# A change to a kernel

A Trainium2 kernel in Tile for eight cores. Each change is traced through the code before it is run; then its result is given, and at the end why.

## The inputs

From the reference program:

~~~python
D_MODEL = 1024
BATCH = 1
SEQ = 256
DEPTH = 1
MOBA_HEADS = 8
MOBA_HEAD_DIM = 64
MOBA_WIDTH = MOBA_HEADS * MOBA_HEAD_DIM
MOBA_BLOCK = 256
MOBA_TOPK = 3
MOBA_QCHUNK = 16
HGRN_HEADS = 4
HGRN_EXPAND = 128
HGRN_HEAD_DIM = 128
HGRN_WIDTH = HGRN_HEADS * HGRN_EXPAND
HGRN_CHUNK = 64
IN_SIZES = (MOBA_WIDTH, MOBA_WIDTH, MOBA_WIDTH,
            HGRN_WIDTH, HGRN_WIDTH, HGRN_WIDTH, HGRN_WIDTH,
            D_MODEL, D_MODEL)
IN_COLS = sum(IN_SIZES)
PEER_HEADS = 8
PEER_NKEYS = 128
PEER_EXPERTS = PEER_NKEYS * PEER_NKEYS
PEER_KEY_DIM = 128
PEER_HALF = PEER_KEY_DIM // 2
PEER_TOPK = 16
PEER_TOKEN_CHUNK = 512
DEEPNORM_ALPHA = (2.0 * DEPTH) ** 0.25
DEEPNORM_BETA = (8.0 * DEPTH) ** -0.25
LN_EPS = 1e-5
RMS_EPS = 1e-6
kernel_name = "hybrid_moba_hgrn2_peer_deepnorm_adaln"
F32 = jnp.float32
_drawn_inputs = setup_float32
def setup_float32(seed: int = 0) -> dict:
    key = jax.random.key(0)
    ks = jax.random.split(key, 20)
    D, L = D_MODEL, DEPTH
    n = jax.random.normal
    return {
        'x': n(ks[0], (BATCH, SEQ, D), F32),
        'c': n(ks[1], (BATCH, D), F32),
        'w_ada': n(ks[2], (L, D, 6 * D), F32) * (0.5 * D ** -0.5),
        'b_ada': n(ks[3], (L, 6 * D), F32) * 0.01,
        'w_in': n(ks[4], (L, D, IN_COLS), F32) * D ** -0.5,
        'w_branch_a': n(ks[5], (L, MOBA_WIDTH, D), F32) * (MOBA_WIDTH ** -0.5 * DEEPNORM_BETA),
        'w_branch_b': n(ks[6], (L, HGRN_WIDTH, D), F32) * (HGRN_WIDTH ** -0.5 * DEEPNORM_BETA),
        'w_out': n(ks[7], (L, D, D), F32) * (D ** -0.5 * DEEPNORM_BETA),
        'hgrn_lb': 1.0 + 0.1 * n(ks[8], (L + 1, HGRN_WIDTH), F32),
        'hgrn_norm_g': 1.0 + 0.01 * n(ks[9], (L, HGRN_WIDTH), F32),
        'ln1_g': 1.0 + 0.01 * n(ks[10], (L, D), F32),
        'ln1_b': 0.01 * n(ks[11], (L, D), F32),
        'peer_wq': n(ks[12], (L, D, PEER_HEADS * PEER_KEY_DIM), F32) * D ** -0.5,
        'peer_subkeys': n(ks[13], (L, PEER_HEADS, 2, PEER_NKEYS, PEER_HALF), F32) * PEER_HALF ** -0.5,
        'peer_u': n(ks[14], (L, PEER_EXPERTS, D), F32) * D ** -0.5,
        'peer_v': n(ks[15], (L, PEER_EXPERTS, D), F32) * DEEPNORM_BETA,
        'ln2_g': 1.0 + 0.01 * n(ks[16], (L, D), F32),
        'ln2_b': 0.01 * n(ks[17], (L, D), F32),
    }
def setup_float32(seed=0):
    import zlib
    import numpy as np
    out = dict(_drawn_inputs(seed))
    spreads = {}
    factors = {'b_ada': 5.304,
     'hgrn_lb': 23.841,
     'hgrn_norm_g': 200.0,
     'ln1_g': 66.909,
     'ln1_b': 66.349,
     'ln2_g': 194.414,
     'ln2_b': 188.271,
     'w_branch_a': 2.78}
    for name, (base, spread) in spreads.items():
        noise = np.random.default_rng([zlib.crc32(name.encode()), seed]).standard_normal(out[name].shape)
        drawn = base * np.exp(spread * noise) if base else spread * noise
        out[name] = __import__('jax').numpy.asarray(drawn.astype(out[name].dtype))
    for name, factor in factors.items():
        out[name] = (out[name] * factor).astype(out[name].dtype)
    return out
def setup_inputs():
    return {k: jnp.asarray(v).astype(jnp.bfloat16) for k, v in setup_float32(0).items()}
~~~

## The kernel

This version passes the check below.

~~~python
import numpy as np
import ml_dtypes
import concourse.bass as bass
import concourse.tile as tile
from concourse import mybir
from concourse.kernels.custom_comms.mesh import (
    tile_mesh_allgather_device,
    tile_mesh_alltoall_device,
    tile_mesh_reducescatter_device,
)
ACT = mybir.ActivationFunctionType
OP = mybir.AluOpType
AX = mybir.AxisListType
BF = mybir.dt.bfloat16
F32 = mybir.dt.float32
U32 = mybir.dt.uint32
G = [list(range(8))]
ALPHA = 2.0 ** 0.25
NOSYNC = mybir.DependencyInfo(mybir.DependencyClass.NoSync, mybir.DependencyReason.DATA)
SYNC = mybir.DependencyInfo(mybir.DependencyClass.Sync, mybir.DependencyReason.DATA)
ALL = ("core_a", "core_b", "hbm")
SEGS = ((0, 1, 16), (1, 1, 8), (2, 2, 5), (4, 4, 3), (8, 8, 1))
ENG = {mybir.EngineType.PE, mybir.EngineType.SP, mybir.EngineType.Activation, mybir.EngineType.DVE, mybir.EngineType.Pool}
PEP = (3,)
START = [int(v) for v in np.cumsum([0] + [c * n for _, c, n in SEGS])]
NC_ = START[-1]
def input_shard_spec():
    return {
        "c": (None, ALL),
        "w_ada": (None, ALL, None),
        "w_branch_a": (None, None, ALL),
        "w_branch_b": (None, None, ALL),
        "w_out": (None, None, ALL),
        "hgrn_lb": (None, ("core_a", "core_b")),
        "hgrn_norm_g": (None, ALL),
        "peer_u": (None, ALL, None),
        "peer_v": (None, ALL, None),
    }
def _consts():
    c = np.zeros((128, 3, 128), np.float32)
    c[:, 0] = np.eye(128)
    c[:, 1] = np.arange(128)[None, :]
    s = np.arange(128)[:, None]
    t = np.arange(128)[None, :]
    c[:, 2] = ((s // 64) == (t // 64)) & (s <= t)
    d = np.zeros((128, 8, 8), np.float32)
    d[:] = (np.arange(128)[:, None] // 16 == np.arange(8)[None])[:, :, None]
    bias = np.zeros((8, 128, 384), np.float32)
    q = np.arange(128)[:, None]
    for h in range(8):
        sl = 2.0 ** -(h + 1)
        for off, qt, nk in ((0, 0, 128), (128, 1, 256)):
            dist = (q + 128 * qt) - np.arange(nk)[None, :]
            bias[h, :, off:off + nk] = np.where(dist >= 0, -sl * dist, -1e30)
    bf = ml_dtypes.bfloat16
    return (np.concatenate([c.reshape(128, -1), d.reshape(128, -1)], 1).astype(bf),
            bias.reshape(1024, 384).astype(bf),
            np.repeat(np.eye(8, dtype=np.float32), 128, axis=0))
def kernel(tc, ins, outs):
    nc = tc.nc
    V, S, P, T = nc.vector, nc.scalar, nc.gpsimd, nc.tensor
    cst_np, bias_np, sel_np = _consts()
    sel_d = nc.inline_tensor(sel_np, name="sel_np")
    cst_d = nc.inline_tensor(cst_np, name="cst_np")
    bias_d = nc.inline_tensor(bias_np, name="bias_np")
    with tc.sbuf_pool(name="sb", bufs=1) as sb, \
            tc.sbuf_pool(name="wk", bufs=2) as wk, \
            tc.psum_pool(name="pt", bufs=2) as pt, \
            tc.psum_pool(name="pm", bufs=2) as pm, \
            tc.psum_pool(name="pa", bufs=4) as pa, \
            tc.manual_schedule(engines=ENG):
        def st(name, shape, dt=F32, tag=None):
            return sb.tile(shape, dt, name=name, tag=tag or name)
        def tr():
            return pt.tile([128, 1024], BF, name="trp", tag="tr")
        def ptf():
            return pt.tile([128, 512], F32, name="trx", tag="tr")
        def mm():
            return pm.tile([128, 512], F32, name="mmp", tag="mm")
        def acc():
            return pa.tile([128, 512], F32, name="accp", tag="acc")
        cT = st("cT", [128, 1], BF)
        nc.sync.dma_start(out=cT[:], in_=ins["c"][0:1, :].rearrange("a p -> p a"))
        wada = st("wada", [128, 5120], BF, "big12")
        wadc = st("wadc", [128, 1024], BF)
        S.dma_start(out=wada[:, 0:2048], in_=ins["w_ada"][0, :, 0:2048])
        xn = st("xn", [128, 2, 1024], BF)
        prm = [st("prm%d" % i, [n, 128], BF) for i, n in enumerate((64, 32))]
        for t in prm:
            V.memset(t[:], 0.0)
        nc.sync.dma_start(out=prm[0][0:48, :], in_=ins["b_ada"][0].rearrange("(r p) -> r p", p=128))
        nc.sync.dma_start(out=prm[0][48:50, :], in_=ins["hgrn_lb"][:, :])
        nc.sync.dma_start(out=prm[0][50:51, 0:64], in_=ins["hgrn_norm_g"][:, :])
        S.dma_start(out=xn[:], in_=ins["x"][0].rearrange("(a p) d -> p a d", p=128))
        cst = st("cst", [128, 448], BF)
        nc.sync.dma_start(out=cst[:], in_=cst_d[:, :])
        S.preload_act_table_set("natural_log_exp_and_others")
        pid = nc.sync.partition_id()
        ident = cst[:, 0:128]
        iota = cst[:, 128:256]
        hmask = cst[:, 256:384]
        hbm = cst[:, 384:448].rearrange("p (h t) -> p h t", h=8)
        ones = st("ones", [128, 128], BF)
        V.memset(ones[:], 1.0)
        onef = st("onef", [128, 128], BF)
        V.memset(onef[:], 1.0 / 1024)
        eps_r = st("eps_r", [128, 1])
        V.memset(eps_r[:], 1e-6)
        eps_l = st("eps_l", [128, 1])
        V.memset(eps_l[:], 1e-5)
        rst = st("rst", [128, 256])
        V.memset(rst[:], 1.0)
        V.memset(rst[:].rearrange("p (n t) -> p n t", n=4)[:, :, 0:1], 0.0)
        bulk = []
        def dep(later, earlier):
            tc.add_manual_dep(later.ins, earlier.ins.name, SYNC, reason="load order")
        def bload(out, in_, depth=5):
            i = nc.sync.dma_start(out=out, in_=in_)
            if len(bulk) >= depth:
                dep(i, bulk[-depth])
            bulk.append(i)
            return i
        win = st("win", [128, 8, 960], BF, "big15")
        wsrc = ins["w_in"][0]
        def wload(col, off, n):
            bload(win[:, :, col:col + n], wsrc[:, bass.ds(off, n)].rearrange("(k p) n -> p k n", p=128))
        p64 = pid * 64
        p128 = pid * 128
        ph = (pid // 2) * 128
        po = (pid // 2) * 256 + 64 - p64
        def hload(kh, col, off, depth=4):
            return bload(win[:, 4 * kh:4 * kh + 4, col:col + 128],
                  wsrc[512 * kh:512 * kh + 512, bass.ds(off, 128)].rearrange("(k p) n -> p k n", p=128), depth)
        hload(0, 576, 2048 + ph)
        def sig(dst, ps):
            S.activation(dst, ps, ACT.Exp, scale=-1.0)
            S.activation(dst, dst, ACT.Ln, bias=1.0)
            S.activation(dst, dst, ACT.Exp, scale=-1.0)
        def warm(n):
            ps = mm()
            for _ in range(n):
                T.matmul(ps[:, 0:128], ones[:], ones[:], start=True, stop=True)
        e0 = st("e0", [128, 1])
        sig(e0[:], cT[:])
        cs = st("cs", [128, 1])
        chl = st("chl", [128, 2], BF)
        V.tensor_tensor(chl[:, 0:1], cT[:], e0[:], OP.mult)
        V.tensor_tensor(cs[:], cT[:], e0[:], OP.mult)
        V.tensor_tensor(chl[:, 1:2], cs[:], chl[:, 0:1], OP.subtract)
        adaT = st("adaT", [128, 48])
        pin = {}
        def ada_part(j0, j1, nm):
            n = j1 - j0
            ps = mm()
            for j in range(j0, j1):
                T.matmul(ps[:, 2 * (j - j0):2 * (j - j0) + 2], wada[:, 128 * j:128 * j + 128] if j < 40 else wadc[:, 128 * j - 5120:128 * j - 4992], chl[:], start=True, stop=True)
            part = st("adap" + nm, [128, n])
            pin[nm] = V.tensor_reduce(part[:], ps[:, 0:2 * n].rearrange("p (j a) -> p j a", a=2), AX.X, OP.add)
            got = st("adag" + nm, [128, 8, n])
            tile_mesh_allgather_device(tc, got[:], part[:], "R p f -> S p R f", replica_groups=G, stream="ada" + nm)
            return got
        def ada_sum(got, j0, j1):
            V.tensor_reduce(adaT[:, j0:j1], got[:].rearrange("p s j -> p j s"), AX.X, OP.add)
        warm(20)
        got = ada_part(0, 16, "a")
        dep(hload(1, 576, 2048 + ph), pin["a"])
        hload(0, 448, 1536 + ph)
        hload(1, 448, 1536 + ph)
        wload(192, 3072 + p64, 64)
        wload(256, p64, 64)
        wload(320, 512 + p64, 64)
        bias = st("bias", [128, 384], BF)
        bload(bias[:], bias_d[bass.ds(p128, 128), :])
        wload(0, 2560 + p64, 64)
        wload(64, 2560 + po, 64)
        wload(384, 1024 + p64, 64)
        for i, nm in enumerate(("ln1_g", "ln1_b", "ln2_g", "ln2_b")):
            nc.sync.dma_start(out=prm[1][8 * i:8 * i + 8, :], in_=ins[nm][0].rearrange("(r p) -> r p", p=128))
        wload(704, 3584 + p128, 128)
        wload(832, 4608 + p128, 128)
        wab = st("wab", [128, 8, 128], BF)
        bload(wab[0:64], ins["w_branch_b"][0].rearrange("(s p) n -> p s n", p=64))
        bload(wab[64:128], ins["w_branch_a"][0].rearrange("(s p) n -> p s n", p=64))
        bload(wada[:, 2048:3584], ins["w_ada"][0, :, 2048:3584])
        bload(wada[:, 3584:5120], ins["w_ada"][0, :, 3584:5120])
        xc = st("xc", [128, 2, 128], BF)
        bload(xc[:], ins["x"][0, :, bass.ds(p128, 128)].rearrange("(a p) d -> p a d", p=128))
        sel = st("sel", [128, 8])
        bload(sel[:], sel_d[bass.ds(p128, 128), :])
        usrc = ins["peer_u"][0].rearrange("(l e) (q d) -> q e l d", e=32, q=4)
        uns = [None] * 8
        ub = []
        usx = st("usx", [128, 2, 8, 256], BF)
        def uload(i, n=1, depth=None, qs=range(4), gate=None):
            if i in (2, 3, 4, 5):
                un = ub[0][:, i - 2:i - 2 + n]
            else:
                un = usx[:, i % 2:i % 2 + n]
            if i in PEP:
                for l in (2 * i, 2 * i + 1):
                    bload(un[:, 0, 4 * (l % 2):4 * (l % 2) + 4].rearrange("p b d -> p (b d)"), ins["peer_u"][0, 128 * l:128 * l + 128, :], 3)
            else:
                for q in qs:
                    b = bload(un[32 * q:32 * q + 32].rearrange("p n b d -> p (n b) d"), usrc[q][:, 8 * i:8 * i + 8 * n, :], depth or 5 - n)
                    if gate is not None:
                        dep(b, gate)
                        gate = None
            for m in range(n):
                uns[i + m] = un[:, m]
        wout = st("wout", [128, 8, 128], BF)
        bload(wout[:], ins["w_out"][0].rearrange("(k p) n -> p k n", p=128), 5)
        sk = st("sk", [128, 8, 128], BF)
        for h in range(0, 8, 4):
            bload(sk[:, h:h + 4].rearrange("n h d -> n h d"), ins["peer_subkeys"][0, h:h + 4].rearrange("h p n d -> n h p d"), 4 if h == 0 else 2)
        uload(0, 1, 6)
        uload(1, 1, 6, range(2))
        iotaE = st("iotaE", [128, 128, 8], BF)
        P.tensor_copy(iotaE[:], iota.unsqueeze(2).to_broadcast([128, 128, 8]))
        hT = st("hT", [128, 8, 256], BF)
        KS = ((0, 1, 2, 3), (4, 5, 6), (7,))
        tx = [tr(), tr(), None]
        warm(6)
        tx[2] = pm.tile([128, 256], BF, name="mmx", tag="mm")
        prmT = st("prmT", [128, 84])
        ptv = pa.tile([128, 1024], BF, name="ptv", tag="acc")
        T.transpose(ptv[:, 0:64], prm[0][:], ident[0:64, 0:64])
        V.tensor_copy(prmT[:, 0:51], ptv[:, 0:51])
        for i, ks in enumerate(KS):
            for kk_, k in enumerate(ks):
                for a in range(2):
                    T.transpose(tx[i][:, 256 * kk_ + 128 * a:256 * kk_ + 128 * a + 128], xn[:, a, 128 * k:128 * k + 128], ident)
        ada_sum(got, 0, 16)
        V.scalar_tensor_tensor(adaT[:, 8:16], adaT[:, 8:16], 1.0, prmT[:, 8:16], OP.add, OP.add)
        V.tensor_tensor(adaT[:, 0:8], adaT[:, 0:8], prmT[:, 0:8], OP.add)
        warm(7)
        for i, ks in enumerate(KS):
            for kk_, k in enumerate(ks):
                src = tx[i][:, 256 * kk_:256 * kk_ + 256]
                if i != 1:
                    V.tensor_scalar(hT[:, k, :], src, adaT[:, 8 + k:9 + k], adaT[:, k:k + 1], OP.mult, OP.add)
                else:
                    S.activation(hT[:, k, :], src, ACT.Identity, bias=adaT[:, k:k + 1], scale=adaT[:, 8 + k:9 + k])
        lb = st("lb", [128, 3])
        V.tensor_tensor(lb[:, 0:1], prmT[:, 48:49], prmT[:, 49:50], OP.subtract)
        sig(lb[:, 0:1], lb[:, 0:1])
        V.tensor_scalar(lb[:, 1:2], lb[:, 0:1], -1.0, 1.0, OP.mult, OP.add)
        V.tensor_scalar(lb[:, 2:3], lb[:, 0:1], 1.0, None, OP.subtract)
        uth = [st("ut%d" % i, [128, 8, 4, 256], BF) for i in range(2)]
        def utr(l):
            V.transpose(uth[l // 8][:, l % 8].bitcast(F32).rearrange("p c (b e) -> p b c e", b=4),
                        uns[l // 2][:, 4 * (l % 2):4 * (l % 2) + 4].bitcast(F32).rearrange("p b (c d) -> p b c d", c=4))
        def utp(l):
            t_ = tr()
            src = uns[l // 2][:, 4 * (l % 2):4 * (l % 2) + 4].rearrange("p q (c i a) -> p q c i a", c=4, a=2)
            for k in range(8):
                for q in range(4):
                    T.transpose(t_[32 * q:32 * q + 32, 128 * k:128 * k + 128], src[:, q, k // 2, :, k % 2], ident, tile_position=(0, 32 * q))
            S.activation(uth[l // 8][:, l % 8].rearrange("p c e -> p (c e)"), t_[:], ACT.Copy)
        KORD = (0, 4, 1, 5, 2, 3, 6, 7)
        def projT(ps, col, m):
            for k in KORD:
                T.matmul(ps, win[:, k, col:col + m], hT[:, k, :], start=(k == 0), stop=(k == 7))
        p_f, p_q, p_n, p_gq = acc(), acc(), acc(), acc()
        projT(p_f[:, 0:256], 576, 128)
        projT(p_gq[:, 0:256], 192, 128)
        p_k = mm()
        projT(p_k[64:128, 0:256], 320, 64)
        projT(p_q[:, 0:256], 448, 128)
        f = st("f", [128, 256])
        sig(f[:], p_f[:, 0:256])
        lf = st("lf", [128, 256])
        S.activation(lf[:], f[:], ACT.Ln, bias=lb[:, 0:1], scale=lb[:, 1:2])
        kk = st("kk", [128, 256])
        qk = st("qk", [128, 2, 256], BF)
        V.tensor_scalar(qk[64:128, 0, :], p_gq[64:128, 0:256], 0.125, None, OP.mult)
        V.tensor_scalar(kk[:], f[:], lb[:, 2:3], lb[:, 1:2], OP.mult, OP.add)
        S.activation(qk[64:128, 1, :], p_k[64:128, 0:256], ACT.Copy)
        b = st("b", [128, 256])
        V.tensor_tensor_scan(b[:], rst[:], lf[:], 0.0, OP.mult, OP.add)
        b3 = b[:].rearrange("p (n t) -> p n t", n=4)
        dl = st("dl", [128, 4, 64])
        V.tensor_tensor(dl[:], b3[:, :, 63:64].to_broadcast([128, 4, 64]), b3, OP.subtract)
        dr = st("dr", [128, 4, 64])
        V.tensor_tensor(dr[:], b3, b3[:, :, 32:33].to_broadcast([128, 4, 64]), OP.subtract)
        drf = dr[:].rearrange("p n t -> p (n t)")
        e1 = st("e1", [128, 256])
        e2 = st("e2", [128, 256])
        e3 = st("e3", [128, 256])
        e4 = st("e4", [128, 256])
        qd = st("qd", [128, 256], BF)
        kd = st("kd", [128, 256], BF)
        qi = st("qi", [128, 256], BF)
        kl = st("kl", [128, 256], BF)
        dec = st("dec", [128, 4])
        qs_ = st("qs_", [128, 256])
        S.activation(e4[:], dl[:].rearrange("p n t -> p (n t)"), ACT.Exp)
        S.activation(e2[:], drf, ACT.Exp, scale=-1.0)
        S.activation(qs_[:], p_q[:, 0:256], ACT.Exp, scale=-1.0)
        S.activation(qs_[:], qs_[:], ACT.Ln, bias=1.0)
        V.tensor_tensor(kl[:], kk[:], e4[:], OP.mult)
        V.tensor_tensor(kd[:], kk[:], e2[:], OP.mult)
        ivn = st("ivn", [128, 2, 192], BF)
        for a in range(2):
            for k in range(8):
                T.matmul(p_n[:, 256 * a:256 * a + 128], hT[:, k, 128 * a:128 * a + 128], win[:, k, 0:128], start=(k == 0), stop=(k == 7))
            for k in range(8):
                T.matmul(p_n[:, 256 * a + 128:256 * a + 192], hT[:, k, 128 * a:128 * a + 128], win[:, k, 384:448], start=(k == 0), stop=(k == 7))
        tkl = tr()
        for a in range(2):
            T.transpose(tkl[:, 128 * a:128 * a + 128], kl[:, 128 * a:128 * a + 128], ident)
        p_sc = mm()
        segs = ((0, 0, 128), (1, 128, 256))
        for a, off, n in segs:
            T.matmul(p_sc[:, off:off + n], qk[64:128, 0, 128 * a:128 * a + 128], qk[64:128, 1, 0:n], start=(a == 0), stop=False)
        for a, off, n in segs:
            T.matmul(p_sc[:, off:off + n], ident, bias[:, off:off + n], start=False, stop=(a == 1))
        S.activation(ivn[:], p_n[:].rearrange("p (a n) -> p a n", a=2)[:, :, 0:192], ACT.Copy)
        S.activation(dec[:], b3[:, :, 63], ACT.Exp)
        S.activation(qs_[:], qs_[:], ACT.Exp, scale=-1.0)
        S.activation(e1[:], drf, ACT.Exp)
        kln = st("kln", [128, 256], BF)
        V.tensor_copy(kln[:], tkl[:, 0:256])
        Sb = st("Sb", [128, 3, 128], BF)
        Sf = st("Sf", [128, 128])
        sd0 = st("sd0", [128, 128])
        p_d = (acc(), acc())
        for n in range(3):
            h0 = 64 * (n % 2)
            a = n // 2
            T.matmul(p_d[n % 2][:, 64 * n:64 * n + 128] if n != 1 else p_d[1][:, 0:128], kln[h0:h0 + 64, 128 * a:128 * a + 128], ivn[h0:h0 + 64, a, 0:128], start=True, stop=True)
        warm(6)
        mx = st("mx", [128, 2])
        sm = st("sm", [128, 2])
        pr = st("pr", [128, 384], BF)
        V.tensor_tensor(qs_[:], p_q[:, 0:256], qs_[:], OP.mult)
        V.tensor_tensor(qd[:], qs_[:], e1[:], OP.mult)
        S.activation(e3[:], b[:], ACT.Exp)
        S.activation(Sb[:, 0, :], p_d[0][:, 0:128], ACT.Copy)
        for a, off, n in segs:
            V.tensor_reduce(mx[:, a:a + 1], p_sc[:, off:off + n], AX.X, OP.max, negate=True)
        P.tensor_tensor(qi[:], qs_[:], e3[:], OP.mult)
        V.tensor_scalar(sd0[:], p_d[0][:, 0:128], dec[:, 1:2], None, OP.mult)
        V.tensor_tensor(Sf[:], sd0[:], p_d[1][:, 0:128], OP.add)
        for a, off, n in segs:
            S.activation(pr[:, off:off + n], p_sc[:, off:off + n], ACT.Exp, bias=mx[:, a:a + 1], accum_out=sm[:, a:a + 1])
        S.activation(Sb[:, 1, :], Sf[:], ACT.Copy)
        V.scalar_tensor_tensor(Sb[:, 2, :], Sf[:], dec[:, 2:3], p_d[0][:, 128:256], OP.mult, OP.add)
        p_a = mm()
        for a in range(2):
            T.matmul(p_a[:, 128 * a:128 * a + 128], kd[:, 128 * a:128 * a + 128], qd[:, 128 * a:128 * a + 128], start=True, stop=True)
        p_ga = ptf()
        projT(p_ga[:, 0:256], 704, 128)
        am = wk.tile([128, 2, 128], BF, name="am")
        V.scalar_tensor_tensor(am[:], p_a[:, 0:256].rearrange("p (a t) -> p a t", a=2), 3e38,
                               hmask.unsqueeze(1).to_broadcast([128, 2, 128]), OP.min, OP.mult)
        warm(8)
        gs = st("gs", [64, 256])
        S.activation(gs[:], p_gq[0:64, 0:256], ACT.Exp, scale=-1.0)
        S.activation(gs[:], gs[:], ACT.Ln, bias=1.0)
        S.activation(gs[:], gs[:], ACT.Exp, scale=-1.0)
        V.reciprocal(sm[:], sm[:])
        for a, off, n in segs:
            V.tensor_scalar(pr[:, off:off + n], pr[:, off:off + n], sm[:, a:a + 1], None, OP.mult)
        p_o = acc()
        for a in range(2):
            T.matmul(p_o[:, 128 * a:128 * a + 128], ivn[:, a, 0:128], am[:, a], start=True, stop=False)
            for n in (2 * a, 2 * a + 1):
                if n:
                    T.matmul(p_o[:, 64 * n:64 * n + 64], Sb[:, n - 1, :], qi[:, 64 * n:64 * n + 64], start=False, stop=(n % 2 == 1))
        osq = st("osq", [128, 256], BF)
        S.activation(osq[:], p_o[:, 0:256], ACT.Square)
        tp = tr()
        for i in range(3):
            T.transpose(tp[:, 128 * i:128 * i + 128], pr[:, 128 * i:128 * i + 128], ident)
        V.scalar_tensor_tensor(gs[:], p_gq[0:64, 0:256], prmT[0:64, 50:51], gs[:], OP.mult, OP.mult)
        pT = st("pT", [128, 384], BF)
        V.tensor_copy(pT[:], tp[:, 0:384])
        p_s = mm()
        T.matmul(p_s[:, 0:256], ones[:], osq[:], start=True, stop=True)
        warm(5)
        p_gb = acc()
        p_y = acc()
        T.matmul(p_y[64:128, 0:128], ivn[:, 0, 128:192], pT[:, 0:128], start=True, stop=True)
        T.matmul(p_y[64:128, 128:256], ivn[:, 0, 128:192], pT[:, 128:256], start=True, stop=False)
        T.matmul(p_y[64:128, 128:256], ivn[:, 1, 128:192], pT[:, 256:384], start=False, stop=True)
        projT(p_gb[:, 0:256], 832, 128)
        rs = st("rs", [64, 256])
        S.activation(rs[:], p_s[0:64, 0:256], ACT.Ln, bias=eps_r[0:64], scale=1.0 / 128)
        S.activation(rs[:], rs[:], ACT.Exp, scale=-0.5)
        yab = st("yab", [128, 256], BF)
        V.tensor_tensor(gs[:], p_o[0:64, 0:256], gs[:], OP.mult)
        S.activation(yab[64:128, :], p_y[64:128, 0:256], ACT.Copy)
        V.tensor_tensor(yab[0:64, :], rs[:], gs[:], OP.mult)
        yall = st("yall", [128, 8, 256], BF)
        tile_mesh_allgather_device(tc, yall[:], yab[:], "R p f -> S p R f", replica_groups=G)
        sga = st("sga", [128, 256])
        sgb = st("sgb", [128, 256])
        sig(sga[:], p_ga[:, 0:256])
        sig(sgb[:], p_gb[:, 0:256])
        got = ada_part(16, 40, "b")
        xoT = st("xoT", [128, 256], F32, "rst")
        xtp = tr()
        for a in range(2):
            T.transpose(xtp[:, 128 * a:128 * a + 128], xc[:, a, :], ident)
        T.transpose(xtp[:, 256:288], prm[1][:], ident[0:32, 0:32])
        V.tensor_scalar(xoT[:], xtp[:, 0:256], ALPHA, None, OP.mult)
        V.tensor_copy(prmT[:, 52:84], xtp[:, 256:288])
        warm(10)
        p_b = acc()
        p_a2 = acc()
        for s in range(8):
            T.matmul(p_b[:, 0:256], wab[0:64, s, :], yall[0:64, s, :], start=(s == 0), stop=(s == 7))
        for s in range(8):
            T.matmul(p_a2[:, 0:256], wab[64:128, s, :], yall[64:128, s, :], start=(s == 0), stop=(s == 7))
        t_ = tr()
        for h in range(8):
            T.transpose(t_[:, 128 * h:128 * h + 128], sk[:, h, :], ident)
        skT = st("skT", [128, 8, 128], BF)
        S.activation(skT[:].rearrange("p h n -> p (h n)"), t_[:], ACT.Copy)
        V.tensor_tensor(sgb[:], sgb[:], p_b[:, 0:256], OP.mult)
        V.tensor_tensor(sga[:], sga[:], p_a2[:, 0:256], OP.mult)
        mix = st("mix", [128, 256], BF)
        mixi = V.tensor_tensor(mix[:], sga[:], sgb[:], OP.add)
        mall = st("mall", [128, 8, 256], BF, "xn")
        tile_mesh_allgather_device(tc, mall[:], mix[:], "R p f -> S p R f", replica_groups=G)
        wq = st("wq", [128, 8, 1024], BF, "big16")
        wqsrc = ins["peer_wq"][0].rearrange("(k p) n -> p k n", p=128)
        uload(1, 1, 6, range(2, 4), mixi)
        for k in range(3):
            bload(wq[:, k, :], wqsrc[:, k, :], 5)
        warm(26)
        ada_sum(got, 16, 40)
        V.tensor_tensor(adaT[:, 16:40], adaT[:, 16:40], prmT[:, 16:40], OP.add)
        gt1 = st("gt1", [128, 9])
        V.tensor_tensor(gt1[:, 0:8], adaT[:, 16:24], sel[:], OP.mult)
        V.tensor_reduce(gt1[:, 8:9], gt1[:, 0:8], AX.X, OP.add)
        LN1G, LN1B, LN2G, LN2B = (prmT[:, 52 + 8 * i:60 + 8 * i] for i in range(4))
        gm = st("gm", [128, 8])
        bm = st("bm", [128, 8])
        V.tensor_scalar(adaT[:, 32:40], adaT[:, 32:40], 1.0, None, OP.add)
        V.tensor_tensor(gm[:], LN1G, adaT[:, 32:40], OP.mult)
        V.tensor_tensor(bm[:], LN1B, adaT[:, 32:40], OP.mult)
        V.tensor_tensor(bm[:], bm[:], adaT[:, 24:32], OP.add)
        for l in range(2):
            utr(l)
        p_out = acc()
        for k in range(8):
            T.matmul(p_out[:, 0:256], wout[:, k, :], mall[:, k, :], start=(k == 0), stop=(k == 7))
        osend = st("osend", [128, 8, 32], F32, "e1")
        osi = V.scalar_tensor_tensor(osend[:].rearrange("p r t -> p (r t)"), p_out[:, 0:256], gt1[:, 8:9], xoT[:], OP.mult, OP.add)
        orecv = st("orecv", [128, 8, 32], F32, "e2")
        tile_mesh_alltoall_device(tc, orecv[:], osend[:], replica_groups=G)
        for k in range(3, 8):
            i = bload(wq[:, k, :], wqsrc[:, k, :], 4)
            if k == 3:
                dep(i, osi)
        ubig = st("ubig", [128, 4, 8, 256], BF, "big15")
        ub.append(ubig)
        uload(2)
        uload(3)
        bload(wadc[:], ins["w_ada"][0, :, 5120:6144], 5)
        uload(4, 2)
        for l in range(2, 4):
            utr(l)
        uload(6, 2)
        vt = st("vt", [128, 16, 1024], BF)
        vsrc = ins["peer_v"][0].rearrange("(l p) d -> p l d", p=128)
        for l in range(16):
            bload(vt[:, l, :], vsrc[:, l, :], 3)
        warm(28)
        b2r = st("b2r", [128, 256], BF)
        P.memset(b2r[:], 0.0)
        nc.sync.dma_start(out=b2r[0:4, :], in_=ins["ln2_b"][0].rearrange("(b f) -> b f", b=4))
        sel4 = st("sel4", [128, 128], BF)
        zox = st("zox", [128, 2, 2, 128], BF)
        P.memset(zox[:], 0.0)
        P.memset(sel4[:], 0.0)
        P.tensor_copy(sel4[0:4, 0:32].rearrange("k (t b) -> k t b", b=4), cst[0:4, 0:4].unsqueeze(1).to_broadcast([4, 8, 4]))
        def bc(ap8, n=32):
            return ap8.unsqueeze(2).to_broadcast([128, 8, n])
        LT = ({"1": "e4", "20": "f", "21": "sga", "22": "f", "23": "sga"}, {"1": "dr", "20": "kk", "21": "sgb", "22": "kk", "23": "sgb"}, {"1": "dl", "20": "lf", "21": "dl", "22": "lf", "23": "dl"})
        def ln_stats(nm, n, low):
            sq = st("sq" + nm, [128, 2, 8, n], BF, LT[0].get(nm))
            low(sq[:, 0])
            return sq
        def ln_sums(sq, r, nm, n):
            z = st("z" + nm, [128, 8, n], F32, LT[1].get(nm))
            m2_ = st("mq" + nm, [128, n])
            if nm == "1":
                pd, pm_, pe_ = ptf(), mm(), acc()
                for o, i in ((pd, 0), (pm_, 0), (pe_, 1)):
                    for k in range(8):
                        T.matmul(o[:, 0:n], onef[:], sq[:, i, k, :], start=(k == 0), stop=(k == 7))
                S.activation(m2_[:], pd[:, 0:n], ACT.Square)
                mu, e2 = pm_[:, 0:n], pe_[:, 0:n]
            else:
                ps = (acc(), acc()) if nm == "23" else (mm(), ptf())
                me = [st("me%d" % i + nm, [128, n]) for i in range(2)]
                for i in range(2):
                    T.matmul(ps[i][:, 0:8 * n], onef[:], sq[:, i].rearrange("p k t -> p (k t)"), start=True, stop=True)
                    V.tensor_reduce(me[i][:], ps[i][:, 0:8 * n].rearrange("p (k t) -> p t k", k=8), AX.X, OP.add)
                mu, e2 = me[0][:], me[1][:]
                S.activation(m2_[:], mu, ACT.Square)
            V.tensor_tensor(z[:], r, mu.unsqueeze(1).to_broadcast([128, 8, n]), OP.subtract)
            return z, e2, m2_
        def ln_rstd(e2, m2_, nm, n):
            var = st("var" + nm, [128, n])
            V.tensor_tensor(var[:], e2, m2_[:], OP.subtract)
            V.tensor_scalar(var[:], var[:], 0.0, None, OP.max)
            S.activation(var[:], var[:], ACT.Ln, bias=eps_l[:])
            S.activation(var[:], var[:], ACT.Exp, scale=-0.5)
            return var[:].unsqueeze(1).to_broadcast([128, 8, n])
        r2 = orecv
        sq1 = ln_stats("1", 32, lambda o: V.tensor_copy(o, r2[:]))
        S.activation(sq1[:, 1], r2[:], ACT.Square)
        z1, e2_, mq_ = ln_sums(sq1, r2[:], "1", 32)
        warm(8)
        rb1 = ln_rstd(e2_, mq_, "1", 32)
        h2n = st("h2n", [128, 8, 32], F32, "dl")
        h2hi = st("h2hi", [128, 8, 32], BF)
        V.tensor_tensor(h2n[:], z1[:], bc(gm[:]), OP.mult)
        V.tensor_tensor(h2n[:], h2n[:], rb1, OP.mult)
        V.tensor_tensor(h2hi[:], h2n[:], bc(bm[:]), OP.add)
        h2a = st("h2a", [128, 8, 256], BF, "hT")
        ps = mm()
        psv = ps[:, 0:256].rearrange("p (v u a t) -> p v u a t", v=2, u=2, a=2)
        for u in range(2):
            for a in range(2):
                for q in range(4):
                    T.matmul(psv[32 * q:32 * q + 32, :, u, a, :], ident[:, bass.ds(64 * u + a, 32, step=2)],
                             h2hi[:, 2 * q:2 * q + 2, :], start=True, stop=True, tile_position=(0, 32 * q))
        h2p = st("h2p", [128, 256], BF, "qd")
        S.activation(h2p[:], ps[:, 0:256], ACT.Copy)
        tile_mesh_allgather_device(tc, h2a[:], h2p[:], "R p f -> S p R f", replica_groups=G)
        x1 = st("x1", [128, 8, 32], F32, "b")
        P.tensor_tensor(x1[:], z1[:], rb1, OP.mult)
        P.tensor_tensor(x1[:], x1[:], bc(LN1G), OP.mult)
        P.tensor_tensor(x1[:], x1[:], bc(LN1B), OP.add)
        Mt = st("Mt", [128, 16, 2, 16], BF)
        P.memset(Mt[:], 0.0)
        p_q2 = acc()
        for k in range(8):
            for h in range(8):
                T.matmul(p_q2[:, 32 * h:32 * h + 32], wq[:, k, 128 * h:128 * h + 128],
                         h2hi[:, k, :], start=(k == 0 and h == 0), stop=(k == 7 and h == 7))
        qf = p_q2[:, 0:256].rearrange("p (h t) -> p h t", h=8)
        qhl = st("qhl", [128, 2, 8, 32], BF)
        V.tensor_copy(qhl[:, 0], qf)
        V.tensor_tensor(qhl[:, 1], qf, qhl[:, 0], OP.subtract)
        warm(8)
        s12 = []
        for p in range(2):
            ps = mm()
            for h in range(8):
                for a in range(2):
                    T.matmul(ps[32 * (h % 4):32 * (h % 4) + 32, 128 * (h // 4):128 * (h // 4) + 128],
                             qhl[64 * p:64 * p + 64, a, h, :], skT[64 * p:64 * p + 64, h, :],
                             start=(a == 0), stop=(a == 1), tile_position=(64 * p, 32 * (h % 4)))
            s12.append(ps)
        ga_ = st("gelu", [128, 16, 8, 32], BF, "big12")
        def mm1(l2, ps):
            for l in range(2):
                for k in range(8):
                    T.matmul(ps[:, 256 * l:256 * l + 256].rearrange("p (s t) -> p s t", s=8),
                             uth[l2 // 4][:, (2 * l2 + l) % 8, k // 2, bass.ds(k % 2, 128, step=2) if l2 not in PEP else slice(128 * (k % 2), 128 * (k % 2) + 128)],
                             h2a[:].rearrange("p s (k t) -> p s k t", k=8)[:, :, k, :], start=(k == 0), stop=(k == 7))
            return ps
        def gelu(l2, ps):
            for l in range(2):
                S.activation(ga_[:, 2 * l2 + l].rearrange("p s t -> p (s t)"), ps[:, 256 * l:256 * l + 256], ACT.Gelu)
        v16 = st("v16", [128, 2, 2, 16])
        i16 = st("i16", [128, 2, 2, 16], U32)
        def chains(*c):
            for ops in zip(*c):
                for f_ in ops:
                    f_()
        def top16(val, idx, src, n):
            tmp = wk.tile([128, n], F32, name="mr%d" % n)
            return [lambda: V.max(val[:, 0:8], src),
                    lambda: V.match_replace(tmp[:], val[:, 0:8], src, -3e38),
                    lambda: V.max_index(idx[:, 0:8], val[:, 0:8], src),
                    lambda: V.max(val[:, 8:16], tmp[:]),
                    lambda: V.max_index(idx[:, 8:16], val[:, 8:16], tmp[:])]
        m1 = [mm1(i, acc()) for i in range(2)]
        for p in range(2):
            chains(*[top16(v16[:, p, g], i16[:, p, g], s12[p][:, 128 * g:128 * g + 128], 128) for g in range(2)])
            if p == 0:
                utr(4)
                utr(5)
        utp(6)
        utp(7)
        m1 += [mm1(i, acc()) for i in range(2, 4)]
        cand = st("cand", [128, 2, NC_], F32, "kd")
        best = st("best", [128, 2, 16])
        cd2 = st("cd2", [128, 2, NC_], F32, "qi")
        cd3 = st("cd3", [128, 2, NC_], F32, "kl")
        for i, (a0, cnt, ln) in enumerate(SEGS):
            o = cand[:, :, START[i]:START[i + 1]].rearrange("p g (a b) -> p g a b", b=ln)
            V.tensor_tensor(o, v16[:, 0, :, a0:a0 + cnt].unsqueeze(3).to_broadcast([128, 2, cnt, ln]),
                            v16[:, 1, :, 0:ln].unsqueeze(2).to_broadcast([128, 2, cnt, ln]), OP.add)
        if16 = st("if16", [128, 2, 2, 16])
        V.tensor_copy(if16[:], i16[:])
        def sel16(g):
            return [lambda: V.max(best[:, g, 0:8], cand[:, g]),
                    lambda: V.match_replace(cd2[:, g], best[:, g, 0:8], cand[:, g], -3e38),
                    lambda: V.max(best[:, g, 8:16], cd2[:, g]),
                    lambda: V.match_replace(cd3[:, g], best[:, g, 8:16], cd2[:, g], -3e38)]
        chains(sel16(0), sel16(1))
        iT = st("iT", [128, 2, 32])
        nb = st("nb", [128, 2])
        zs = st("zs", [128, 2])
        V.tensor_scalar(nb[:], best[:, :, 0], -1.0, None, OP.mult)
        V.transpose(iT[:].rearrange("p n t -> p (n t)"), if16[:].rearrange("p n g k -> p (n g k)"))
        ge = st("ge", [128, 2, NC_])
        eb = st("eb", [128, 2, 16])
        for g in range(2):
            S.activation(eb[:, g], best[:, g], ACT.Exp, bias=nb[:, g:g + 1], accum_out=zs[:, g:g + 1])
        for g in range(2):
            S.activation(ge[:, g], cand[:, g], ACT.Exp, bias=nb[:, g:g + 1])
        S.preload_act_table_set("gelu_and_others")
        utr(8)
        utr(9)
        ib = st("ib", [128, 2, 32], BF)
        V.tensor_copy(ib[:], iT[:])
        V.reciprocal(zs[:], zs[:])
        V.scalar_tensor_tensor(ge[:], cd3[:], -2e38, ge[:], OP.is_lt, OP.mult)
        for i, (a0, cnt, ln) in enumerate(SEGS):
            V.tensor_tensor(Mt[:, 0:ln, :, a0:a0 + cnt].rearrange("p b g a -> p g a b"),
                            ge[:, :, START[i]:START[i + 1]].rearrange("p g (a b) -> p g a b", b=ln),
                            zs[:].unsqueeze(2).unsqueeze(3).to_broadcast([128, 2, cnt, ln]), OP.mult)
        MT = st("MT", [128, 16, 32], BF, "rst")
        V.transpose(MT[:].rearrange("p b t -> p (b t)"), Mt[:].rearrange("p b g a -> p (b g a)"))
        o3s = [st("o3_%d" % q, [128, 8, 16, 8], BF) for q in range(4)]
        o1s = [None] * 4
        o2s = [None] * 4
        xss = [None] * 4
        def o3(q, eng):
            eng.tensor_tensor(o3s[q][:], MT[:, :, 8 * q:8 * q + 8].unsqueeze(1).to_broadcast([128, 8, 16, 8]),
                              hbm.unsqueeze(2).to_broadcast([128, 8, 16, 8]), OP.mult)
        def hot(q, n):
            o = wk.tile([128, 128, 8], BF, name="o%d" % (n + 1))
            V.tensor_tensor(o[:], iotaE[:], ib[:, n, 8 * q:8 * q + 8].unsqueeze(1).to_broadcast([128, 128, 8]), OP.is_equal)
            (o1s, o2s)[n][q] = o
        def xstep(q):
            o3f = o3s[q][:].rearrange("p h b t -> p (h b) t")
            xss[q] = []
            for q4 in range(2):
                px = ptf()
                for t in range(4):
                    T.matmul(px[:, 128 * t:128 * t + 128], o3f[:, :, 4 * q4 + t], o1s[q][:, :, 4 * q4 + t], start=True, stop=True)
                x_ = wk.tile([128, 512], BF, name="xs")
                S.activation(x_[:], px[:], ACT.Copy)
                xss[q].append(x_)
        gsx = st("gsx", [128, 2, 8, 16, 8], BF, "xn")
        gsd = [gsx[:, 0], gsx[:, 1], st("gsend2", [128, 8, 16, 8], BF, "gs1")[:], st("gsend3", [128, 8, 16, 8], BF, "gs2")[:]]
        grx = st("grx", [128, 2, 8, 128], BF, "yall")
        grecv = [grx[:, 0], grx[:, 1], st("grecv2", [128, 8, 128], BF, "skT")[:], st("grecv3", [128, 8, 128], BF, "gr2")[:]]
        def gstep(q):
            for q4 in range(2):
                ps = mm()
                for t in range(4):
                    T.matmul(ps[:, 128 * t:128 * t + 128], o2s[q][:, :, 4 * q4 + t], xss[q][q4][:, 128 * t:128 * t + 128], start=True, stop=True)
                dst = gsd[q][:, :, :, 4 * q4:4 * q4 + 4].rearrange("p r l t -> p t (r l)")
                src = ps[:].rearrange("p (t i) -> p t i", t=4)
                if q == 3 and q4 == 1:
                    V.tensor_copy(dst, src)
                else:
                    S.activation(dst, src, ACT.Copy)
            tile_mesh_alltoall_device(tc, grecv[q], gsd[q].rearrange("p r l t -> p r (l t)"), replica_groups=G)
        for q in range(3):
            o3(q, P)
        utr(10)
        utr(11)
        hot(0, 0)
        hot(0, 1)
        for i in range(4):
            gelu(i, m1[i])
        m1.append(mm1(4, ptf()))
        gelu(4, m1[4])
        m1.append(mm1(5, acc()))
        hot(1, 0)
        utr(12)
        utr(13)
        got = ada_part(40, 48, "c")
        xstep(0)
        gelu(5, m1[5])
        m1.append(mm1(6, acc()))
        hot(1, 1)
        gstep(0)
        xstep(1)
        gelu(6, m1[6])
        utr(14)
        utr(15)
        m1.append(mm1(7, acc()))
        gstep(1)
        hot(2, 0)
        hot(2, 1)
        gelu(7, m1[7])
        xstep(2)
        S.preload_act_table_set("natural_log_exp_and_others")
        hot(3, 0)
        wgx = None
        wt = [None] * 4
        def wmul(q):
            if q == 0:
                w_ = st("wg0", [128, 16, 8, 8], BF, "sk")[:]
            elif q == 3:
                w_ = st("wg3", [128, 16, 8, 8], BF, "s12")[:]
            else:
                w_ = wgx[:, q - 1]
            for l0, l1 in ((0, 10), (10, 16)) if q == 0 else ((0, 16),):
                V.tensor_tensor(w_[:, l0:l1], ga_[:, l0:l1, :, 8 * q:8 * q + 8],
                                grecv[q].rearrange("p s (l t) -> p l s t", l=16)[:, l0:l1], OP.mult)
            wt[q] = w_
        class Grp:
            pass
        def m2(g, l0, l1):
            for l in range(l0, l1):
                for j in range(8):
                    T.matmul(g.ys[:, 64 * j:64 * j + 64], vt[:, l, 128 * j:128 * j + 128],
                             wt[g.i][:, l].rearrange("p s t -> p (s t)"), start=(l == 0 and j == 0), stop=(l == 15 and j == 7))
        ysx = (st("ysa", [128, 2, 8, 8, 8], BF, "wab"), st("ysb", [128, 2, 8, 8, 8], BF, "wout"))
        yrx = st("yrx", [128, 4, 8, 64], BF, "xn")
        def exchange(g):
            ysend = ysx[g.i // 2][:, g.i % 2]
            S.activation(ysend.rearrange("p r j t -> p j r t"), g.ys[:].rearrange("p (j r t) -> p j r t", j=8, r=8), ACT.Copy)
            g.yr = yrx[:, g.i]
            tile_mesh_alltoall_device(tc, g.yr, ysend.rearrange("p r j t -> p r (j t)"), replica_groups=G, stream="y")
        def resid(g):
            t0 = 8 * g.i
            ps = mm()
            for s in range(8):
                T.matmul(ps[:, 0:64], ident, g.yr[:, s, :], start=(s == 0), stop=(s == 7))
            yf = st("yf%d" % g.i, [128, 8, 8], F32, ("e3", "dr")[g.i % 2])
            g.r3 = st("r3%d" % g.i, [128, 8, 8], F32, ("qs_", "e1")[g.i % 2])
            V.tensor_tensor(yf[:], ps[:, 0:64].rearrange("p (j t) -> p j t", j=8), bc(adaT[:, 40:48], 8), OP.mult)
            V.scalar_tensor_tensor(g.r3[:], x1[:, :, t0:t0 + 8], ALPHA, yf[:], OP.mult, OP.add)
            g.sq = ln_stats("2%d" % g.i, 8, lambda o: V.scalar_tensor_tensor(o, x1[:, :, t0:t0 + 8], ALPHA, yf[:], OP.mult, OP.add))
            S.activation(g.sq[:, 1], g.r3[:], ACT.Square)
        def norm(g):
            nm = "2%d" % g.i
            z2, e2, mq = ln_sums(g.sq, g.r3[:], nm, 8)
            rb_ = ln_rstd(e2, mq, nm, 8)
            zg = st("zg" + nm, [128, 8, 8], F32, LT[2].get(nm))
            V.tensor_tensor(zg[:], z2[:], bc(LN2G, 8), OP.mult)
            g.zo = zox[:, g.i % 2]
            V.tensor_tensor(g.zo[:, :, 0:32].rearrange("p a (t b) -> p b a t", b=4), zg[:].rearrange("p (b a) t -> p b a t", a=2),
                            rb_.rearrange("p (b a) t -> p b a t", a=2), OP.mult)
        def store(g):
            t0 = 8 * g.i
            ps = (ptf(), mm())
            for a in range(2):
                T.matmul(ps[a][:, 0:128], sel4[:], b2r[:, 128 * a:128 * a + 128], start=True, stop=False)
            for a in range(2):
                T.matmul(ps[a][:, 0:128], g.zo[:, a], ident, start=False, stop=True)
            on = st("on%d" % g.i, [32, 256], BF, ("osq", "bias")[g.i % 2])
            V.tensor_copy(on[:, 0:128], ps[0][0:32, 0:128])
            S.activation(on[:, 128:256], ps[1][0:32, 0:128], ACT.Copy)
            og = st("og%d" % g.i, [32, 8, 256], BF, ("big16", "ut0", "ut1", "big16")[g.i])
            tile_mesh_allgather_device(tc, og[:], on[:], "R p f -> S p R f", replica_groups=G, stream="o")
            nc.sync.dma_start(out=outs[0][0].rearrange("(r t) (b d) -> r t b d", t=32, b=4)[:, t0:t0 + 8].rearrange("r t b d -> (t b) r d"), in_=og[:])
        gg = []
        for i in range(4):
            g = Grp()
            g.i = i
            g.ys = acc()
            gg.append(g)
        wmul(0)
        hot(3, 1)
        o3(3, V)
        ada_sum(got, 40, 48)
        V.tensor_tensor(adaT[:, 40:48], adaT[:, 40:48], prmT[:, 40:48], OP.add)
        m2(gg[0], 0, 10)
        gstep(2)
        xstep(3)
        wgx = st("wgx", [128, 2, 16, 8, 8], BF, "hT")
        wmul(1)
        m2(gg[0], 10, 16)
        gstep(3)
        exchange(gg[0])
        m2(gg[1], 0, 8)
        wmul(2)
        m2(gg[1], 8, 14)
        resid(gg[0])
        m2(gg[1], 14, 16)
        exchange(gg[1])
        m2(gg[2], 0, 4)
        norm(gg[0])
        wmul(3)
        m2(gg[2], 4, 11)
        store(gg[0])
        m2(gg[2], 11, 13)
        resid(gg[1])
        m2(gg[2], 13, 16)
        exchange(gg[2])
        m2(gg[3], 0, 4)
        norm(gg[1])
        m2(gg[3], 4, 11)
        store(gg[1])
        m2(gg[3], 11, 13)
        resid(gg[2])
        m2(gg[3], 13, 16)
        exchange(gg[3])
        norm(gg[2])
        warm(12)
        resid(gg[3])
        store(gg[2])
        warm(6)
        norm(gg[3])
        warm(12)
        store(gg[3])
~~~

## The check

Each version is built for the chip and then run in the instruction-level simulator with its race detector on. The run must end, and the outputs must be finite and agree with the reference within bounds. A version can fail by a data race, a semaphore race, a deadlock, NaN or inf, wrong values, a read of memory that it has not written, or a refusal by the build. The simulator fills memory that was never written with NaN and refuses most reads of bytes that still belong to an earlier tile. Tile gives a tile its slot at its first write; tiles of one tag take their slots in the order in which the code first writes them, while other ready work may be reordered; a deadlock over slots is found when the kernel is built.

## Change 1, to the kernel above

~~~diff
--- before.py
+++ after.py
@@ -505,6 +505,10 @@
             return z, e2, m2_
         def ln_rstd(e2, m2_, nm, n):
             var = st("var" + nm, [128, n])
+            if nm == "1":
+                V.scalar_tensor_tensor(var[:], e2, 1e-5, m2_[:], OP.add, OP.subtract)
+                P.tensor_scalar(var[:], var[:], 1e-5, -0.5, OP.max, OP.pow)
+                return var[:].unsqueeze(1).to_broadcast([128, 8, n])
             V.tensor_tensor(var[:], e2, m2_[:], OP.subtract)
             V.tensor_scalar(var[:], var[:], 0.0, None, OP.max)
             S.activation(var[:], var[:], ACT.Ln, bias=eps_l[:])
@@ -514,7 +518,7 @@
         sq1 = ln_stats("1", 32, lambda o: V.tensor_copy(o, r2[:]))
         S.activation(sq1[:, 1], r2[:], ACT.Square)
         z1, e2_, mq_ = ln_sums(sq1, r2[:], "1", 32)
-        warm(8)
+        warm(20)
         rb1 = ln_rstd(e2_, mq_, "1", 32)
         h2n = st("h2n", [128, 8, 32], F32, "dl")
         h2hi = st("h2hi", [128, 8, 32], BF)
~~~

### Trace

1. The diff, hunk by hunk.
 - Hunk 1: `ln_rstd` gets a branch for `nm == "1"`. A VectorE `scalar_tensor_tensor` writes `var` [128, 32] fp32 from `e2` and `m2_`. Then a GpSimd `tensor_scalar` rewrites `var` in place with max and pow, and the function returns early. Two ScalarE activations and two VectorE ops are skipped for this one call.
 - Hunk 2: `warm(8)` becomes `warm(20)` before the call. It touches one tile of PSUM tag "mm" and the TensorE queue.

2. Is the arithmetic unchanged? The old branch computes `e2 - m2_`, clamps it at 0.0, then takes `ACT.Ln` with bias `eps_l` = 1e-5 and `ACT.Exp` with scale -0.5, giving (max(v,0)+1e-5)^-0.5. The new one computes (e2 + 1e-5) - m2_ = v + 1e-5, then max with 1e-5, then pow -0.5. Since max(v+1e-5, 1e-5) = max(v,0)+1e-5, the two are equal. With v = 1 both give about 0.999995; with v = -1e-7 both give 316.2. The operand order is (in0 op0 scalar) op1 in1, as in `V.scalar_tensor_tensor(adaT[:, 8:16], adaT[:, 8:16], 1.0, prmT[:, 8:16], OP.add, OP.add)`; with subtract, `m2_` is taken from the sum. The sign is right. The base is at least 1e-5, so pow meets neither zero nor a negative number.

3. Are the operands legal for their engines? For "1", `mu, e2 = pm_[:, 0:n], pe_[:, 0:n]`, so `e2` lies in PSUM and `m2_` is the SBUF tile `mq1`. VectorE therefore has one PSUM tensor input, within the one-input limit of the Trainium skill's PSUM page. The GpSimd op reads and writes `var`, created by `st("var" + nm, [128, n])` from the SBUF pool `sb`; no PSUM reaches GpSimd. Both scalars are immediates. Pow on GpSimd: the Trainium skill does not say which ALU operations the engine's `tensor_scalar` takes. No printed line refuses it, so a small doubt remains for the build.

4. Who writes the bytes before they are read? `mq1` is written by `S.activation(m2_[:], pd[:, 0:n], ACT.Square)`, and `pe_` by eight matmuls with start at k=0 and stop at k=7, columns 0 to 31. `var1` is a tag of its own with one slot: VectorE writes all 32 columns, GpSimd rewrites them, and then `V.tensor_tensor(h2n[:], h2n[:], rb1, OP.mult)` and `P.tensor_tensor(x1[:], z1[:], rb1, OP.mult)` read them. Could the reads overtake the rewrite? The tile framework tracks accesses per tile and emits the semaphores, so VectorE to GpSimd, GpSimd to VectorE and GpSimd to GpSimd are each ordered. The GPSIMD page's hazard concerns partitions another core wrote; here core k reads its own 16 partitions on both sides, because every operand starts at partition 0.

5. Can the GpSimd position in the queue cause a cycle? `manual_schedule` covers Pool. Before the new op come `P.memset(b2r[:], 0.0)`, the `zox` and `sel4` work, and whatever the alltoall of `osend` placed there. The new op waits for VectorE, which waits for the statistics, which wait for `orecv`; everything that exchange needs was emitted earlier. The allgather of `h2p` comes later and depends on `h2hi`, hence on `var`; its work is emitted after the rewrite. The `x1` ops also follow. No edge points backward.

6. PSUM slots of hunk 2. `warm` calls `ps = mm()` once and then loops, so 20 trips write columns 0 to 127 of the same tile, each with start and stop set; the slot count matches the version with 8. The tag "mm" has two slots: `pm_` is taken in `ln_sums`, the warm tile takes the other, and `psv`'s `mm()` takes the one `pm_` leaves after the `z` subtraction, emitted before `warm`. The later `mm()` for `s12`, after `warm(8)`, rotates the same way. The twelve extra matmuls read `ones`, written at the start, and touch no other bank. `pe_` is an "acc" tile, released after the new VectorE read; that is one read, at the position of the old subtraction.

7. Removed ScalarE work: does another op rely on it? `eps_l` is still read by the "20" to "23" calls. The Ln and Exp wrote only `var`. The table set for Ln and Exp stays in use later at `eb`, and `preload_act_table_set("gelu_and_others")` still follows that. ScalarE's next op here is the copy to `h2p`, which waits for the matmuls on its own data.

8. Weighing. The riskiest new access is the GpSimd in-place rewrite of `var` between VectorE's write and VectorE's multiply, and it is closed by tile tracking on one SBUF tile. The remaining doubt is acceptance of pow on GpSimd, which no printed line decides. The forecast is a run that ends with matching values.

Verdict before the run: it passes the check (chance of passing: 88 in 100).

### Result

The version was refused by the build.

~~~text
AssertionError: tensor_scalar on nc.gpsimd: op0=max and op1=pow must each be one of bypass, add, subtract, mult, max, min, is_equal, is_gt, is_ge, is_le, is_lt, the Pool engine's TENSOR_SCALAR op set (neuron-cc: NCC_IXCG966 "Instruction engine check failed (Pool)"; a bit-vector op pair is a Vector-engine-only form there, NCC_IBIR766). not_equal and the bit-vector ops run on nc.vector.tensor_scalar; divide, pow, mod and abs_max on neither engine's tensor_scalar
~~~

## Why change 1 failed

Another version passed the same check. Against the failing version:

~~~diff
--- before.py
+++ after.py
@@ -505,10 +505,6 @@
             return z, e2, m2_
         def ln_rstd(e2, m2_, nm, n):
             var = st("var" + nm, [128, n])
-            if nm == "1":
-                V.scalar_tensor_tensor(var[:], e2, 1e-5, m2_[:], OP.add, OP.subtract)
-                P.tensor_scalar(var[:], var[:], 1e-5, -0.5, OP.max, OP.pow)
-                return var[:].unsqueeze(1).to_broadcast([128, 8, n])
             V.tensor_tensor(var[:], e2, m2_[:], OP.subtract)
             V.tensor_scalar(var[:], var[:], 0.0, None, OP.max)
             S.activation(var[:], var[:], ACT.Ln, bias=eps_l[:])
~~~

The build stops on one instruction in the added branch of `ln_rstd`: `P.tensor_scalar(var[:], var[:], 1e-5, -0.5, OP.max, OP.pow)`, where `P` is `nc.gpsimd`. The rule comes from the message. Both operations of a `tensor_scalar` on that engine must belong to the Pool engine's TENSOR_SCALAR set: bypass, add, subtract, mult, max, min and five comparisons. `OP.max` is in the set; `OP.pow` is not, so the assertion fails while the kernel is being built.

The branch is reached when `rb1 = ln_rstd(e2_, mq_, "1", 32)` is traced, since `nm == "1"` holds there. The values in `var`, the slots and the order of events play no part. The message adds that pow is on neither engine's `tensor_scalar`, so issuing the same line from `V` would be refused too.

The repair deletes the whole branch. The call then falls through to the subtraction, the clamp at 0.0, and the `ACT.Ln` and `ACT.Exp` activations, which form the same reciprocal root on ScalarE. That removes the illegal instruction, so it cures the fault rather than silencing the check. The `scalar_tensor_tensor` line goes with it, though the message does not object to that line.

On a chip. The build refuses this version, so no program exists and nothing reaches a chip.

The trace in hindsight. Step 3 met the deciding line and stopped short: "no printed line refuses it, so a small doubt remains for the build". It treated the lack of a stated rule as near-permission, and step 8 repeated this as "which no printed line decides". The passing kernel gives pow on no engine: its printed `tensor_scalar` calls use mult, add, subtract and max, and its only printed GpSimd arithmetic is `tensor_tensor` with mult and add. Each -0.5 power is built from Ln followed by Exp with `scale=-0.5`. The exact set is known only from the builder's rules, but a new operation on a new engine deserved far more than a small doubt.

Step 6 holds: the tile from `warm` is allocated between `pm_` and the `mm()` behind `psv`, as it says, and the version that passed keeps `warm(20)`. Step 2's arithmetic holds: the two formulas agree apart from rounding. Step 3 is right that `e2` is the only PSUM input.

To carry over. When a change moves a step to a `tensor_scalar` on `nc.gpsimd`, check each of its two operations against that engine's accepted set; `pow` is refused there, and by the message on the Vector engine's `tensor_scalar` as well.
